# Two attention layers, then attention with linear recurrence and product-key experts

A Trainium2 kernel in raw Bass, and a series of changes to it. Each change is traced through the code, then its result is given.

The kernel builds a list of stages (gemm, norm, split, attend, conv, scan, peer and others) and lets the sync, tensor, scalar and vector engines each walk that list in its own instruction stream. In a gemm stage weight panels arrive by DMA in a ring of two slots (four for the dense panels), the scalar and vector engines split them into high and low parts, the tensor engine multiplies into PSUM banks, and the scalar or vector engine evacuates each output. Each output carries a bank and a running number `ev` per evacuating engine, and `evac`, `out_full`, `hi_ready` and `lo_ready` order the producers and consumers inside a stage. Between stages each compute engine drains and raises its `done` semaphore, and `begin` makes the other engines wait for the counts of the stages before. In the last layer the scalar engine evacuates the eight `lx` chunks, the conv stage turns them into `xc`, and the lru gemm and `dve_scan` read `xc`.

## The inputs

The reference program's inputs, by name, type and shape:

~~~text
x: float32 [1, 256, 2048]
c: float32 [1, 2048]
ctx: float32 [1, 256, 2048]
c_ctx: float32 [2048]
w_ada: float32 [2, 2048, 6144]
b_ada: float32 [2, 6144]
norm_g: float32 [2, 2048]
w_in: float32 [2, 2048, 4672]
q_gain: float32 [2, 128]
k_gain: float32 [2, 128]
cq_gain: float32 [2, 512]
ckv_gain: float32 [2, 512]
w_uq: float32 [2, 512, 1536]
w_ukv: float32 [2, 512, 2048]
w_out: float32 [2, 2048, 2048]
final_g: float32 [2048]
c_2: float32 [1, 2048]
w_ada_2: float32 [1, 2048, 12288]
b_ada_2: float32 [1, 12288]
g_mix_2: float32 [1, 2048]
w_in_2: float32 [1, 2048, 5128]
b_f_2: float32 [1, 8]
conv_w_2: float32 [1, 4, 1024]
conv_b_2: float32 [1, 1024]
lru_w_a_2: float32 [1, 8, 128, 128]
lru_b_a_2: float32 [1, 1024]
lru_w_x_2: float32 [1, 8, 128, 128]
lru_b_x_2: float32 [1, 1024]
lru_lambda_2: float32 [1, 1024]
g_attn_out_2: float32 [1, 1024]
g_lru_out_2: float32 [1, 1024]
w_out_2: float32 [1, 2048, 2048]
g_ffn_2: float32 [1, 2048]
peer_w_q_2: float32 [1, 2048, 2048]
peer_k1_2: float32 [1, 8, 128, 128]
peer_k2_2: float32 [1, 8, 128, 128]
peer_u_2: float32 [1, 16384, 2048]
peer_v_2: float32 [1, 16384, 2048]
g_final_2: float32 [2048]
~~~

## The kernel

This version passes the check below. Parts that the changes do not touch are left out, as marked.

~~~python
from contextlib import ExitStack
import numpy as np
import concourse.bass as bass
from concourse import mybir
F32 = mybir.dt.float32
F32R = mybir.dt.float32r
U32 = mybir.dt.uint32
ALU = mybir.AluOpType
ACT = mybir.ActivationFunctionType
AX_X = mybir.AxisListType.X
P = 128
D = 2048
DC = D // P
S = 256
T2 = 2 * S
DEPTH = 2
EPS = 1e-6
HEADS = 8
KV_HEADS = 2
HD = 128
ROPE_D = 64
RANK = 512
RC = RANK // P
SLOTS = 2
HALVES = 4
TILES = 16
PANEL = TILES * P
GRID_W = 64
THETA = 10000.0
LRU_C = 8.0
TOPK = 16
EARLY = 3
EARLY_STEPS = 2 * TOPK + 10
EARLY_SLOTS = 3
DENSE_SLOTS = 4
N_KEYS = 128
N_EXP = N_KEYS * N_KEYS
NEG = -1e30
CTX, LAT = 0, 1
GQA_SCALE = float(HD) ** -0.5
MLA_SCALE = float(HD + ROPE_D) ** -0.5
COLS = {}
# ... lines 43 to 49 left out
NCOLS = _n
CONSTS = {}
# ... lines 52 to 56 left out
NCONSTS = _n
ADA = [3 * DC] * DEPTH + [6 * DC]
ADA0 = [0, 3 * DC, 6 * DC]
N_ADA = sum(ADA)
X_AFTER = 4
def out_chunk(i):
    return (i + DC // 2) % DC
# ... lines 64 to 73 left out
def build(nc, panels, ada, xin, cvec, cols_d, consts_d, bada_d, bf_d, peer_u, peer_v, out):
    plan = make_plan()
    ctx = ExitStack()
    with ctx:
        def sb(name, shape, dt=F32):
            return ctx.enter_context(nc.sbuf_tensor(name, shape, dt))
        def sem(name):
            return ctx.enter_context(nc.semaphore(name))
        psum = ctx.enter_context(nc.psum_tensor("psum", [P, 8, 512], F32))
        HL = 0
        HALF = DC * T2
        AR = HL + 2 * HALF
        RING = AR + 10752
        WHL = RING + SLOTS * PANEL
        ADAR = WHL + HALVES * PANEL
        CACT = ADAR + 2 * D
# ... lines 90 to 93 left out
        xstore = nc.dram_tensor("xstore", [P, DC * S], F32).ap()
        dots = nc.dram_tensor("dots", [N_EXP * S, 1], F32).ap()
        gstore = nc.dram_tensor("gstore", [P, DC * T2], F32).ap()
# ... lines 97 to 104 left out
        def split_view(name, off, *shape):
            return nc.alloc_sbuf_tensor_at(name, [P] + list(shape), F32R, offset=(base_h if off < AR else base_r) + 4 * off)
# ... lines 107 to 132 left out
        stat = sb("stat", [P, 3, 4])
        def col(name, i=0):
            return cols[:, COLS[name] + i:COLS[name] + i + 1]
        def con(name, w):
            return consts[:, CONSTS[name]:CONSTS[name] + w]
# ... lines 138 to 201 left out
        ada_after = {}
        def stage(kind, **kw):
            st = dict(kind=kind, n0=dict(totals), k=len(stages), **kw)
            stages.append(st)
            return st
        def gemm(first, n, make):
            st = stage("gemm", outs=[], engines=("pe", "act", "dve"))
            for g in range(first, first + n):
                made = make(plan[g], g % SLOTS)
                for j, o in enumerate(made):
                    if "x" in o:
                        o["half"] = totals["half"]
                        totals["half"] += 2
                        split_out.append(o)
                        split_of[g] = o
                    if "store" in o:
                        o["gate"] = totals["gate"]
                        totals["gate"] += 1
                    o.update(g=g, n=totals["out"], bank=totals["out"] % 4, ev=totals[o["eng"]],
                             last=j == len(made) - 1, ada=0)
                    totals["out"] += 1
                    totals[o["eng"]] += 1
                    outs.append(o)
                    st["outs"].append(o)
                if g in ada_after:
                    made[-1]["ada"] = ada_after[g]
                    made[-1]["ada0"] = totals["ada"]
                    totals["ada"] += ada_after[g]
            return st
# ... lines 231 to 248 left out
        def split(x, hi, lo):
            stage("split", x=x, hi=hi, lo=lo, xh=totals["xh"], engines=("act", "dve"))
            totals["xh"] += len(x)
        def add(st, made):
            for o in made:
                o.update(g=None, n=totals["out"], bank=totals["out"] % 4, ev=totals[o["eng"]], last=False, ada=0)
                totals["out"] += 1
                totals[o["eng"]] += 1
                outs.append(o)
                st["outs"].append(o)
        def attend(units):
            st = stage("attend", units=units, engines=("pe", "act", "dve"))
            for u in units:
                u.update(n=totals["unit"], hn=totals["head"])
                totals["unit"] += 1
                totals["head"] += u["last"]
            return st
        rest = N_ADA - 2 * DC
        need = ADA0[2] - 2 * DC
        def spread(first, chunks, weights):
            at = 0.0
            for j, w in enumerate(weights):
                before, at = at, at + w
                ada_after[first + j] = round(chunks * at / sum(weights)) - round(chunks * before / sum(weights))
# ... lines 273 to 276 left out
        X = region(AR, DC, T2)
        for layer in range(DEPTH):
# ... lines 279 to 287 left out
            H = region(HL + HALF, DC, T2)
# ... lines 289 to 361 left out
            def mla_kq(h, q=q, kn=kn, qr=qr, kr=kr):
                half = slice(64 * (h % 2), 64 * (h % 2) + 64)
                return [(q[:, h, :], kn[:, h, :], full), (qr[:, h // 2, :], kr, half)]
            attend(head_units(mla_kq, lambda h, c, vm=vm: vm[:, c, h, :], MLA_SCALE,
                              lambda h, G=G2: G[:, h, lo:T2], lambda h, Y=Y2: Y[:, h, lo:T2]))
            src = "xin" if layer == 0 else "xstore"
            stage("load_x", x=X[:, 8:16, :], src=src, part=1, engines=("sp",))
            split([Y2[:, h, lo:T2] for h in range(8)], [h_hi[:, 8 + h, lo:T2] for h in range(8)],
                  [h_lo[:, 8 + h, lo:T2] for h in range(8)])
            stage("load_x", x=X[:, 0:8, :], src=src, part=0, engines=("sp",))
            def out_proj(p, slot, lo=lo, layer=layer):
                oc = out_chunk(p[2])
                return [dict(x=(h_hi[:, :, lo:T2], h_lo[:, :, lo:T2]), w=T2 - lo,
                             eng="V", part=oc // 8, squares=[X[:, oc, lo:T2]], resid=[(X[:, oc, a:b], (a - lo, b - lo), mod[:, ADA0[layer] + 2 * DC + oc, s:s + 1])
                                             for a, b, s in ((0, S, CTX), (S, T2, LAT)) if a >= lo])]
            summed = gemm(g, DC, out_proj)
            g += DC
            if layer == DEPTH - 1:
                norm([dict(x=[X[:, c, S:T2] for c in range(DC)], w=D, summed=summed, gain=[("final_g", c) for c in range(DC)])])
            stage("store_x", x=X, engines=("sp",))
        X = X[:, :, S:T2]
        H = region(HL + DC * S, DC, S)
# ... lines 384 to 386 left out
        LXW = S + 3
        lx = region(AR + 6144, 8, LXW)
        ly = region(AR + 6144 + 8 * LXW, 8, S)
        fl = region(AR + 6144 + 8 * LXW + 2048, S)
        assert 6144 + 8 * LXW + 2048 + S <= 10752
        B = HL + HALF
        Y = region(B, DC, S)
        xc = region(B + 4096, 8, S)
        ga = region(HL + 4096, 8, S)
        gb = region(HL + 6144, 8, S)
        sel = region(B + 6144, HEADS, P)
        cumq = region(B + 7168, S)
        ncum = region(B + 7424, S)
        halves = dict(hi=[l_hi[:, c, :] for c in range(DC)], lo=[l_lo[:, c, :] for c in range(DC)])
        stage("scale", g="g_mix", gi=0, a=ADA0[2], streams=(LAT,), engines=("dve",))
        norm([dict(x=[X[:, c, :] for c in range(DC)], w=D, y=[H[:, c, :] for c in range(DC)],
                   streams=[(slice(0, S), LAT)], a=ADA0[2], **halves)])
        def in2(p, slot):
            _, kind, i = p
            dst, act = {"q": (q2, ACT.Copy), "k": (k2, ACT.Copy), "v": (v2T, ACT.Copy), "f": (None, ACT.Copy),
                        "lx": (lx, ACT.Copy), "ly": (ly, ACT.Gelu_apprx_tanh)}[kind]
            dst = fl if kind == "f" else lx[:, i, 3:LXW] if kind == "lx" else dst[:, i, :]
            return [dict(x=(l_hi, l_lo), w=S, eng="A", dst=dst, act=act, forget=kind == "lx" and i == 1)]
        st = gemm(g, 41, in2)
        vouts = [o for o in st["outs"] if 16 <= o["g"] - g < 24]
        add(st, [dict(turn=[v2T[:, 4 * b + j, P * t:P * t + P] for j in range(4)], after=vouts, eng="VA"[b],
                      dst=v2[:, t, 4 * b:4 * b + 4, :], view="p (j d) -> p j d", act=ACT.Copy)
                 for t in range(2) for b in range(2)])
        g += 41
        units = []
        for h in range(HEADS):
            for qt in range(2):
                nk = P * (qt + 1)
                units.append(dict(s=[(q2[:, h, qt * P:qt * P + P], k2[:, h, 0:nk])], nk=nk,
                                  v=[v2[:, c, h, :] for c in range(nk // P)], scale=GQA_SCALE, last=qt == 1,
                                  col=qt * P, out=(0, S), gate=None, y=Y[:, h, :], forget=h, qt=qt))
        attend(units)
        stage("conv", engines=("dve",))
        def lru(p, slot):
            res = []
            for n in range(8):
                res.append(dict(groups=[((0, S), [(ring[:, slot, 2 * n, :], xc[:, n, :])]),
                                        ((S, T2), [(ring[:, slot, 2 * n + 1, :], xc[:, n, :])])],
                                eng="A", lru=n))
            return res
        gemm(g, 1, lru)
        g += 1
        stage("scan", engines=("act", "dve"))
        norm([dict(x=[Y[:, i + c, :] for c in range(8)], w=1024, gain=[(gain, c) for c in range(8)],
                   hi=halves["hi"][i:i + 8], lo=halves["lo"][i:i + 8]) for i, gain in ((0, "g_attn"), (8, "g_lru"))])
        X2, H2 = region(AR, DC, S), region(AR + 4096, DC, S)
        stage("load_x", x=X2, src="xstore", part=0, engines=("sp",))
        def out2(p, slot):
            oc = p[2]
            return [dict(x=(l_hi, l_lo), w=S, eng="V", part=0, squares=[X2[:, oc, :]],
                         resid=[(X2[:, oc, :], (0, S), mod[:, ADA0[2] + 2 * DC + oc, LAT:LAT + 1])])]
        summed = gemm(g, DC, out2)
        g += DC
        stage("scale", g="g_ffn", gi=0, a=ADA0[2] + 3 * DC, streams=(LAT,), engines=("dve",))
        norm([dict(x=[X2[:, c, :] for c in range(DC)], w=D, y=[H2[:, c, :] for c in range(DC)],
                   streams=[(slice(0, S), LAT)], a=ADA0[2] + 3 * DC, summed=summed, **halves)])
        pq = region(B, DC, S)
        def pqp(p, slot):
            return [dict(x=(l_hi, l_lo), w=S, eng="A", act=ACT.Copy, dst=pq[:, p[2], :])]
        gemm(g, DC, pqp)
        g += DC
        scores = region(B + 4096, 16, 2 * P)
        def pkeys(p, slot):
            res = []
            for n in range(16):
                t, h = n // 8, n % 8
                res.append(dict(groups=[((P * a, P * a + P), [(pq[:, 2 * h + a, t * P:t * P + P], ring[:, slot, 2 * h + a, :])])
                                        for a in range(2)], eng="VA"[n % 2], dst=scores[:, n, :], act=ACT.Copy))
            return res
        gemm(g, 1, pkeys)
        g += 1
        def extra(made):
            st = stage("gemm", outs=[], engines=("pe", "act", "dve"))
            add(st, made)
            return st
        hx = region(AR + 8192, D)
        extra([dict(turn=[H2[:, 4 * b + j, 0:P] for j in range(4)], eng="VA"[b % 2], act=ACT.Copy,
                    dst=hx[:, 512 * b:512 * b + 512]) for b in range(4)])
        def dense(p, slot):
            return [dict(x=(l_hi, l_lo), w=S, eng="A", act=ACT.Copy,
                         store=dots.rearrange("(e t) o -> e (t o)", t=S)[P * p[2]:P * p[2] + P, :])]
# ... lines 473 to 476 left out
        assert g == len(plan)
        stage("peer", engines=("act", "dve"))
        res = []
        for c2 in range(DC // 2):
            res.append(dict(turn=[yacc[:, t, P * c:P * c + P] for c in (2 * c2, 2 * c2 + 1) for t in range(2)],
                            eng="V", squares=[X2[:, 2 * c2 + i, :] for i in range(2)],
                            resid=[(X2[:, 2 * c2 + i, :], (S * i, S * i + S),
                                             mod[:, ADA0[2] + 5 * DC + 2 * c2 + i, LAT:LAT + 1]) for i in range(2)]))
        summed = extra(res)
        norm([dict(summed=summed, x=[X2[:, c, :] for c in range(DC)], w=D, gain=[("g_final", c) for c in range(DC)])])
        stage("store_out", x=X2, engines=("sp",))
        assert totals["ada"] == N_ADA - DC, totals
        for st in stages:
            if st["kind"] == "norm" and "hi" in st["groups"][0]:
                nxt = next(s_ for s_ in stages[st["k"]:] if s_["kind"] == "gemm")
                st["next"], nxt["norm"] = nxt, st
                if nxt["outs"][0]["half"] % HALVES:
                    for gr in st["groups"]:
                        gr["rt"] = region(WHL + PANEL // 2, 2, T2)
        early = [gr for st in stages if st["kind"] == "norm" for gr in st["groups"] if gr.get("early")]
        def ended(e, k):
            return sum(e in s["engines"] for s in stages[:k])
        def begin(eng, me, st):
            upto = st["norm"]["k"] if me == "pe" and "norm" in st else st["k"]
            for e in ("pe", "act", "dve"):
                if e != me and ended(e, upto):
                    eng.wait_ge(done[e], ended(e, upto))
            n_in = [sum(s["kind"] == "load_x" and s["part"] == i for s in stages[:st["k"]]) for i in range(2)]
            n_out = sum(s["kind"] == "store_x" for s in stages[:st["k"]])
            n_g = sum(s["kind"] == "load_g" for s in stages[:st["k"]])
            for i in range(2):
                if n_in[i] and st["kind"] in ("norm", "mods") and me in ("dve", "act"):
                    eng.wait_ge(x_in[i], 16 * n_in[i])
            if n_g and me == "dve" and st["kind"] == "attend":
                eng.wait_ge(g_in, 16 * n_g)
            if n_out and me != "sp" and st["kind"] == "gemm":
                eng.wait_ge(x_out, 16 * n_out)
        S_BANK, T_BANK, O_BANK = 0, 3, 6
        def bank(n):
            return psum[:, n, :]
        globals()["STAGES"] = stages
        block = ctx.enter_context(nc.Block())
        @block.sync
        def _(sp):
            sp.dma_start(cols[:, :], cols_d).then_inc(const_in, 16)
            sp.dma_start(consts[:, :], consts_d).then_inc(const_in, 16)
            sp.dma_start(bada[:, :], bada_d).then_inc(const_in, 16)
            sp.dma_start(bf[:, :], bf_d).then_inc(const_in, 16)
            last_out = {o["g"]: o["n"] + 1 for o in outs if o["g"] is not None}
            nxt, nout = 0, 0
            def load_u(i):
                s_ = (i - first_u) % DENSE_SLOTS
                sp.dma_start(region(dense_at[s_], PANEL), panels[i]).then_inc(u_in[s_], 16)
            def load_panel(i):
                sp.dma_start(region(RING + (i % SLOTS) * PANEL, PANEL), panels[i]).then_inc(w_in_s[i % SLOTS], 16)
            for st in stages:
                if st["kind"] == "load_x" and st["k"] > 0:
                    begin(sp, "sp", st)
                    if nout:
                        sp.wait_ge(x_out, 16 * nout)
                    src = (xin if st["src"] == "xin" else xstore).rearrange("p (c t) -> p c t", c=DC)
                    c0 = 8 * st["part"]
                    src = src[:, c0:c0 + st["x"].shape[1], :]
                    dst = st["x"] if st["x"].shape[2] == src.shape[2] else st["x"][:, :, S:T2]
                    sp.dma_start(dst, src).then_inc(x_in[st["part"]], 16)
                elif st["kind"] == "load_g":
                    begin(sp, "sp", st)
                    c0, c1 = st["chunks"]
                    n_gates = sum("gate" in o for s_ in stages[:st["k"]] for o in s_.get("outs", ()))
                    for i in range(3):
                        sp.wait_ge(g_out[i], 16 * ((n_gates + 2 - i) // 3))
# ... lines 548 to 559 left out
                elif st["kind"] == "mods":
                    while nxt < DC:
# ... lines 562 to 565 left out
                        if nxt == X_AFTER:
                            sp.dma_start(stages[0]["x"], xin.rearrange("p (c t) -> p c t", c=DC)).then_inc(x_in[0], 16)
                elif st["kind"] == "gemm":
                    gs = [o["g"] for o in st["outs"] if o["g"] is not None]
# ... lines 570 to 588 left out
        NSLOT = 8
        UNITS = 2 * HEADS - EARLY
# ... lines 591 to 594 left out
        def small(*shape, dt=F32):
            v = region(small_at[0], *shape)
            small_at[0] += int(np.prod(shape))
            return v if dt is F32 else v.bitcast(dt)
# ... lines 599 to 669 left out
        def one_unit(s_, n):
            if isinstance(n, int):
                return s_[:, n, :]
            return s_[:, bass.ds(n, 1), :].rearrange("p a b -> p (a b)")
# ... lines 674 to 691 left out
        def pe_output(pe, o, chunks=None):
            if o["n"] >= 4:
                prev = outs[o["n"] - 4]
                pe.wait_ge(evac[prev["eng"]], prev["ev"] + 1)
            if "turn" in o:
                for p_ in o.get("after", []):
                    pe.wait_ge(evac[p_["eng"]], p_["ev"] + 1)
                for j, a in enumerate(o["turn"]):
                    ins = pe.transpose(bank(o["bank"])[:, j * P:j * P + P], a, ident)
# ... lines 701 to 749 left out
            def stats(gr):
                if not gr.get("early") and not gr.get("summed"):
                    pe_stats(pe, gr)
            def swap(gr):
                if gr["sw"] >= 2:
                    pe.wait_ge(roped, gr["sw"] - 1)
                if gr.get("stat", True):
                    pe.wait_ge(normed, gr["ms"] + 1)
                pe.matmul(bank(6 + gr["sw"] % 2)[:, 0:S], con("swap2" if gr["pair"] else "swap", P), gr["rope"],
                          start=True, stop=True).then_inc(swapped, 1)
# ... lines 760 to 781 left out
            def turn(u):
                if u["n"] >= 3:
                    pe.wait_ge(pt_ready, u["n"] - 2)
                pe.wait_ge(p_ready, u["n"] + 1)
                for c in range(u["nk"] // P):
                    ins = pe.transpose(bank(T_BANK + u["n"] % 3)[:, c * P:c * P + P], prob[:, u["n"] % 3, c * P:c * P + P], ident)
                ins.then_inc(t_ready, 1)
# ... lines 789 to 818 left out
        def raw_panel(g):
            if g < first_u:
                return ring[:, g % SLOTS, :, :], w_in_s[g % SLOTS], 16 * (g // SLOTS + 1)
            n, s_ = divmod(g - first_u, DENSE_SLOTS)
            return region(dense_at[s_], TILES, P), u_in[s_], 16 * (n + 1)
# ... lines 824 to 831 left out
        def out_width(o):
            if "x" in o:
                return (0, o["w"])
            return (0, 512) if "turn" in o else (o["groups"][0][0][0], o["groups"][-1][0][1])
# ... lines 836 to 846 left out
        def dve_half(dve, o, i):
            m = o["half"] + i
            dve.wait_ge(hi_ready, m + 1)
            dve.tensor_tensor(w_lo[:, m % HALVES, :, :], raw_panel(o["g"])[0][:, 8 * i:8 * i + 8, :],
                              w_hi[:, m % HALVES, :, :].bitcast(F32), ALU.subtract).then_inc(lo_ready, 1)
        def act_gemm(act, st, chain):
            def part(o, i):
                act_half(act, o, i)
            def taken(o):
# ... lines 856 to 859 left out
                if "sums" in st:
                    act.wait_ge(evac["V"], o["ev"] + 1)
                    for i, x in enumerate(o["squares"]):
                        n = st["sums"]["sq0"] + p_ * len(o["squares"]) + i
# ... lines 864 to 874 left out
                if "lru" in o:
                    n = o["lru"]
                    act.activation(ga[:, n, :], b[:, 0:S], ACT.Sigmoid, bias=col("b_a", n))
                    act.activation(gb[:, n, :], b[:, S:T2], ACT.Sigmoid, bias=col("b_x", n)).then_inc(evac["A"], 1)
                    return
                a0, a1 = out_width(o)
                src = b[:, a0:a1]
                if "store" in o:
                    dst = gate_st[:, o["gate"] % 3, a0:a1]
                    act.activation(dst, src, o["act"]).then_inc(evac["A"], 1)
                    act.wait_ge(evac["A"], o["ev"] + 1)
                    act.dma_start(o["store"], dst).then_inc(g_out[o["gate"] % 3], 16)
                    return
                if "view" in o:
                    src = src.rearrange(o["view"], d=P, **({"i": 2} if " i " in o["view"] else {}))
                act.activation(o["dst"], src, o["act"]).then_inc(evac["A"], 1)
            def taken_early(o):
                taken(o)
                act_early(act, o["n"] - st["outs"][0]["n"])
# ... lines 894 to 898 left out
        def act_split(act, st, chain):
            for x, hi in zip(st["x"], st["hi"]):
                act.activation(hi, x, ACT.Copy).then_inc(xh_ready, 1)
        def dve_split(dve, st, chain):
            for j, (x, hi, lo_) in enumerate(zip(st["x"], st["hi"], st["lo"])):
                dve.wait_ge(xh_ready, st["xh"] + j + 1)
                dve.tensor_tensor(lo_, x, hi.bitcast(F32), ALU.subtract)
        def dve_modulates(c):
            return c % 5 in (1, 3)
        def act_squares(act, gr):
            for j, x in enumerate(gr["x"]):
                n = gr["sq0"] + j
                if n >= 2:
                    act.wait_ge(sq_used, n - 1)
                act.activation(sq[:, n % 2, 0:x.shape[-1]], x, ACT.Square).then_inc(sq_ready, 1)
# ... lines 914 to 929 left out
        def act_norm(act, st, chain):
            act.preload_act_table_set("natural_log_exp_and_others")
            gs = [gr for gr in st["groups"] if gr.get("stat", True)]
            def squares(gr):
                if not gr.get("early") and not gr.get("summed"):
                    act_squares(act, gr)
            def root(gr):
                if not gr.get("early"):
                    act_root(act, gr, chain)
# ... lines 939 to 946 left out
            for gr in gs:
# ... lines 948 to 950 left out
                def rounded(c):
                    if "streams" in gr and not dve_modulates(c):
                        act.wait_ge(modulated, gr["md"] + sum(not dve_modulates(i) for i in range(c + 1)))
                    act.activation(gr["hi"][c], ys[c], ACT.Copy).then_inc(xh_ready, 1)
                for c, y in enumerate(ys):
# ... lines 956 to 980 left out
            def copy(u):
                act.wait_ge(t_ready, u["n"] + 1)
                if u["n"] >= 2:
                    act.wait_ge(o_ready, u["n"] - 1)
                act.activation(probT[:, u["n"] % 2, 0:u["nk"]], bank(T_BANK + u["n"] % 3)[:, 0:u["nk"]], ACT.Copy).then_inc(pt_ready, 1)
# ... lines 986 to 1001 left out
        def act_scan(act, st, chain):
            act.wait_ge(la_ready, 1)
            act.activation(lru_e, ga, ACT.Exp)
            act.activation(lru_t, ga, ACT.Tanh).then_inc(th_ready, 1)
            act.wait_ge(bt_ready, 1)
            act.activation(lru_t, lru_t, ACT.Sqrt, scale=-1.0).then_inc(bs_ready, 1)
        def act_wexp(act, n):
            act.wait_ge(vs_ready, n + 1)
            act.activation(vexp[:, :], vs[:, :], ACT.Exp, bias=nvs[:, 0:1], accum_out=nvs[:, 1:2]).then_inc(wexp_ready, 1)
        def early_row(step, first):
            a, b = divmod(step - first, 5)
            return 4 * a + b if 0 <= a < TOPK // 4 and b < 4 else None
        def act_early(act, k_):
            n, step = divmod(k_, EARLY_STEPS)
            if n < EARLY and step == 1:
                act_wexp(act, n)
            if n < EARLY and step == 21:
                act.wait_ge(early_used, 2 * TOPK * n + TOPK)
                act.activation(gel16[:, :], act16[:, n % 2, :], ACT.Gelu_apprx_tanh).then_inc(gelu_ready, 1)
        def dve_early(dve, k_, chain):
# ... lines 1022 to 1040 left out
            if j is not None:
# ... lines 1042 to 1044 left out
                dve.scalar_tensor_tensor(yacc[:, 0, :], early_rows[:, r % EARLY_SLOTS, :], coef[:, j:j + 1], yacc[:, 0, :],
                                         ALU.mult, ALU.add).then_inc(early_used, 1)
        def act_peer(act, st, chain):
            def gelu(i, par):
                act.wait_ge(act_in[par], (i - par) * (8 * TOPK) + 16 * TOPK)
                act.wait_ge(coef_ready, i + EARLY)
                act.activation(gel16[:, :], act16[:, par, :], ACT.Gelu_apprx_tanh).then_inc(gelu_ready, 1)
# ... lines 1052 to 1062 left out
        def _(act):
            link = [0]
            def chain(ins):
                link[0] += 1
                ins.then_inc(act_link, 1)
                act.wait_ge(act_link, link[0])
# ... lines 1069 to 1074 left out
            act.activation(sc[:, :, :].rearrange("p a b -> p (a b)"), cols[:, COLS["cvec"]:COLS["cvec"] + 2 * DC],
                           ACT.Silu).then_inc(sc_ready, 1)
            for st in stages:
                if "act" in st["engines"]:
                    begin(act, "act", st)
                    {"gemm": act_gemm, "norm": act_norm, "mods": act_mods, "attend": act_attend, "scan": act_scan, "split": act_split,
                     "peer": act_peer}[st["kind"]](act, st, chain)
                    act.drain().then_inc(done["act"], 1)
        def ada_chunk(dve, n, chain):
# ... lines 1084 to 1086 left out
            for v_, m in ((0, CTX), (1, LAT)) if a < ADA0[2] else ((0, LAT),):
                chain(dve.tensor_tensor_reduce(junk[:, :], w, cact[:, v_, :], 1.0, 0.0, ALU.mult, ALU.add,
                                               mod[:, a, m:m + 1]))
            ns = slice(0, 2) if a < ADA0[2] else slice(1, 2)
            dve.tensor_scalar(mod[:, a, ns], mod[:, a, ns], bada[:, a:a + 1], None, ALU.add).then_inc(ada_used, 1)
        def dve_mods(dve, st, chain):
            for a in range(st["chunks"]):
                ada_chunk(dve, a, chain)
            dve.wait_ge(adak_col, 1)
            dve.tensor_tensor(mod[:, DC:2 * DC, :], bank(6)[:, 0:2 * DC].rearrange("p (c s) -> p c s", s=2),
                              bada[:, DC:2 * DC].unsqueeze(2).broadcast_to([P, DC, 2]), ALU.add)
        def dve_scale(dve, st, chain):
            a, gc = st["a"] + DC, COLS[st["g"]] + st["gi"]
            for v_ in st["streams"]:
                dve.scalar_tensor_tensor(scl[:, :, v_], mod[:, a:a + DC, v_], 1.0, cols[:, gc:gc + DC], ALU.add, ALU.mult)
        def dve_gemm(dve, st, chain):
            def part(o, i):
                dve_half(dve, o, i)
            def taken(o):
                if o["eng"] == "V":
                    dve.wait_ge(out_full, o["n"] + 1)
                    b = bank(o["bank"])
                    if "resid" in o:
                        if "part" in o:
                            n_in = sum(s_["kind"] == "load_x" and s_["part"] == o["part"] for s_ in stages[:st["k"]])
                            dve.wait_ge(x_in[o["part"]], 16 * n_in)
                        for x, (a0, a1), gate in o["resid"]:
                            ins = dve.scalar_tensor_tensor(x, b[:, a0:a1], gate, x, ALU.mult, ALU.add)
                    else:
                        a0, a1 = out_width(o)
                        src = b[:, a0:a1]
                        if "view" in o:
                            src = src.rearrange(o["view"], d=P, **({"i": 2} if " i " in o["view"] else {}))
                        ins = dve.tensor_copy(o["dst"], src)
                    ins.then_inc(evac["V"], 1)
                if o.get("forget"):
                    dve.wait_ge(evac["A"], o["ev"])
                    dve_forget(dve, st, chain)
                p_ = o["n"] - st["outs"][0]["n"]
                if p_ < len(st.get("split", ())):
                    x, hi, lo_, n = st["split"][p_]
                    dve.wait_ge(xh_ready, n + 1)
                    dve.tensor_tensor(lo_, x, hi.bitcast(F32), ALU.subtract)
                for j in range(o["ada"]):
                    ada_chunk(dve, o["ada0"] + j, chain)
            def taken_early(o):
                taken(o)
                dve_early(dve, o["n"] - st["outs"][0]["n"], chain)
            if st.get("early"):
                chain(dve.memset(yacc, 0.0))
            paced(st, part, taken_early if st.get("early") else taken)
        def dve_norm(dve, st, chain):
            gs = st["groups"]
            LAG = 4
            def remainder(gr, j):
                dve.wait_ge(xh_ready, gr["xh"] + j + 1)
                dve.tensor_tensor(gr["lo"][j], gr.get("y", gr["x"])[j], gr["hi"][j].bitcast(F32),
                                  ALU.subtract).then_inc(xl_ready, 1)
            def scale(gr):
                dve.wait_ge(rinv_ready, gr["ms"] + 1)
                r = gr.get("rt", rt)[:, gr["ms"] % 2, 0:gr["x"][0].shape[-1]]
                for j, x in enumerate(gr["x"]):
                    if "y" in gr:
                        ins = dve.tensor_tensor(gr["y"][j], x, r, ALU.mult)
                        if dve_modulates(j):
                            chain(ins)
                            for s_, v_ in gr["streams"]:
                                ins = dve.tensor_scalar(gr["y"][j][:, s_], gr["y"][j][:, s_], scl[:, j, v_:v_ + 1],
                                                        mod[:, gr["a"] + j, v_:v_ + 1], ALU.mult, ALU.add)
                    else:
                        ins = dve.scalar_tensor_tensor(x, x, col(*gr["gain"][j]), r, ALU.mult, ALU.mult)
                    if "hi" in gr:
                        ins.then_inc(xn_ready, 1)
                        if j in (1, 3) and gr is gs[0] and "next" in st:
                            dve_half(dve, st["next"]["outs"][0], j // 2)
                        if j >= LAG:
# ... lines 1163 to 1179 left out
            for i in range(len(gs) + 2):
                if i < len(gs) and gs[i].get("stat", True):
                    scale(gs[i])
                if i >= 2 and "rope" in gs[i - 2]:
                    if gs[i - 2].get("stat", True):
                        dve.wait_ge(normed, gs[i - 2]["ms"] + 1)
                    rotate(gs[i - 2])
        def dve_attend(dve, st, chain):
            us = st["units"]
            def maximum(u):
                sv = stat[:, u["n"] % 3, :]
                dve.wait_ge(s_ready, u["n"] + 1)
                chain(dve.reduce_max(sv[:, 0:1], bank(S_BANK + u["n"] % 3)[:, 0:u["nk"]], AX_X))
                dve.tensor_scalar(sv[:, 1:2], sv[:, 0:1], -u["scale"], None, ALU.mult).then_inc(max_ready, 1)
            def normalise(u):
                sv, p = stat[:, u["n"] % 3, :], prob[:, u["n"] % 3, 0:u["nk"]]
                dve.wait_ge(exp_ready, u["n"] + 1)
                chain(dve.reciprocal(sv[:, 3:4], sv[:, 2:3]))
                dve.tensor_scalar(p, p, sv[:, 3:4], None, ALU.mult).then_inc(p_ready, 1)
            def take(u):
                dve.wait_ge(o_ready, u["n"] + 1)
                o = bank(O_BANK + u["hn"] % 2)[:, u["out"][0]:u["out"][1]]
                if u["gate"] is None:
                    dve.tensor_copy(u["y"], o).then_inc(o_used, 1)
                else:
                    dve.tensor_tensor(u["y"], o, u["gate"], ALU.mult).then_inc(o_used, 1)
            for i in range(len(us) + 4):
                if i < len(us):
                    maximum(us[i])
                if 1 <= i <= len(us):
                    normalise(us[i - 1])
                if i >= 4 and us[i - 4]["last"]:
                    take(us[i - 4])
        def dve_forget(dve, st, chain):
            z = fl[0:HEADS, :]
            chain(dve.tensor_scalar(z, z, bf[:, :], None, ALU.add))
            dve.tensor_scalar(fm[:, :], z, 0.0, None, ALU.min).then_inc(fz_ready, 1)
            chain(dve.memset(sq[0:HEADS, 1, 0:S], 1.0))
            dve.tensor_copy(sel[0:HEADS, :, :], ident[0:HEADS, 0:HEADS].unsqueeze(2).broadcast_to([HEADS, HEADS, P]))
            dve.wait_ge(fl_ready, 1)
            chain(dve.tensor_tensor(fm[:, :], fm[:, :], sq[0:HEADS, 0, 0:S], ALU.subtract))
            chain(dve.tensor_tensor_scan(fm[:, :], sq[0:HEADS, 1, 0:S], fm[:, :], 0.0, ALU.mult, ALU.add))
            dve.tensor_scalar(cumq[0:HEADS, :], fm[:, :], 1.0 / GQA_SCALE, None, ALU.mult)
            dve.tensor_scalar(ncum[0:HEADS, :], fm[:, :], -1.0 / GQA_SCALE, None, ALU.mult)
            lt = lam_t[:, 1, :]
            chain(dve.tensor_scalar(lt, cols[:, COLS["lam"]:COLS["lam"] + 8], -1.0, 0.0, ALU.mult, ALU.max))
            dve.wait_ge(lam_ready, 1)
            chain(dve.tensor_tensor(lt, lt, lam_t[:, 0, :], ALU.add))
            dve.tensor_scalar(lt, lt, -LRU_C, None, ALU.mult)
        def dve_conv(dve, st, chain):
            chain(dve.memset(lx[:, :, 0:3], 0.0))
            for n in range(8):
                ins = dve.tensor_scalar(xc[:, n, :], lx[:, n, 0:S], col("conv_w", n), col("conv_b", n), ALU.mult, ALU.add)
            for j in range(1, 4):
                chain(ins)
                for n in range(8):
                    ins = dve.scalar_tensor_tensor(xc[:, n, :], lx[:, n, j:j + S], col("conv_w", 8 * j + n), xc[:, n, :],
                                                   ALU.mult, ALU.add)
        def dve_scan(dve, st, chain):
            for n in range(8):
                ins = dve.tensor_scalar(ga[:, n, :], ga[:, n, :], lam_t[:, 1, n:n + 1], None, ALU.mult)
            ins.then_inc(la_ready, 1)
            chain(dve.tensor_tensor(lru_x, gb, xc, ALU.mult))
            dve.wait_ge(th_ready, 1)
            chain(dve.tensor_tensor(gb, lru_e, lru_e, ALU.mult))
            dve.scalar_tensor_tensor(lru_t, gb, 1.0, lru_t, ALU.add, ALU.mult).then_inc(bt_ready, 1)
            dve.wait_ge(bs_ready, 1)
            chain(dve.tensor_tensor(lru_x, lru_x, lru_t, ALU.mult))
            for n in range(8):
                ins = dve.tensor_tensor_scan(gb[:, n, :], lru_e[:, n, :], lru_x[:, n, :], 0.0, ALU.mult, ALU.add)
            chain(ins)
            dve.tensor_tensor(Y[:, 8:16, :], gb, ly, ALU.mult)
        def top16(dve, link, s, sb_, v, ix):
            dve.sem_inc(held_dve, 1)
            link(dve.max(v[:, 0:8], s))
            dve.sem_inc(held_dve, 1)
            dve.max_index(ix[:, 0:8], v[:, 0:8], s)
            link(dve.match_replace(sb_, v[:, 0:8], s, -3e38))
            dve.sem_inc(held_dve, 1)
# ... lines 1259 to 1261 left out
        def choose_keys(dve, n, link):
            dve.tensor_copy(tok[:, :], one_unit(tokens, n))
            link(dve.tensor_copy(s12[:, :, :].rearrange("p a b -> p (a b)"), one_unit(scores, n)))
            for a in range(2):
                link(top16(dve, link, s12[:, a, :], s12b[:, a, :], v16[:, a, :], i16[:, a, :]))
        def choose_experts(dve, n, par, link):
            dve.tensor_copy(i16f[:, :, :], i16[:, :, :])
            link(dve.tensor_tensor(cand[:, :].rearrange("p (a b) -> p a b", a=TOPK),
                                   v16[:, 0, :].unsqueeze(2).broadcast_to([P, TOPK, TOPK]),
                                   v16[:, 1, :].unsqueeze(1).broadcast_to([P, TOPK, TOPK]), ALU.add))
            link(top16(dve, link, cand[:, :], candb[:, :], vs[:, :], ic[:, :]))
            dve.tensor_scalar(nvs[:, 0:1], vs[:, 0:1], -1.0, None, ALU.mult).then_inc(vs_ready, 1)
# ... lines 1274 to 1289 left out
        def choose(dve, n, par, link):
            choose_keys(dve, n, link)
            choose_experts(dve, n, par, link)
        def dve_peer(dve, st, chain):
            STEPS = 25
            def unit(n, par, t, more):
                count = [0]
                def link(ins):
                    count[0] += 1
                    ins.then_inc(peer_link, 1)
                    dve.wait_ge(peer_link, n * STEPS + count[0])
# ... lines 1301 to 1303 left out
                dve.wait_ge(gelu_ready, n + (EARLY + 1))
                if not more:
                    dve.wait_ge(row_used, n * TOPK)
                dve.tensor_tensor(coef[:, :], gel16[:, :], wgt[:, par, :], ALU.mult).then_inc(coef_ready, 1)
                dve.wait_ge(coef_ready, n + (EARLY + 1))
                for j in range(TOPK):
# ... lines 1310 to 1312 left out
                    dve.scalar_tensor_tensor(yacc[:, t, :], rows[:, j % NSLOT, :], coef[:, j:j + 1], yacc[:, t, :],
                                             ALU.mult, ALU.add).then_inc(row_used, 1)
            choose(dve, EARLY, 0, chain)
            first = HEADS - EARLY
# ... lines 1317 to 1320 left out
            with dve.Fori(first // 2, (UNITS - 3) // 2) as i:
                for k_ in (1, 2):
                    unit(i * 2 + k_, k_ % 2, 1, True)
            unit(UNITS - 2, 1, 1, True)
            unit(UNITS - 1, 0, 1, False)
        @block.vector
        def _(dve):
            link = [0]
            def chain(ins):
                link[0] += 1
                ins.then_inc(dve_link, 1)
                dve.wait_ge(dve_link, link[0])
            dve.memset(ones[:, :], 1.0).then_inc(setup_done, 1)
            dve.memset(eps_t[:, :], EPS).then_inc(setup_done, 1)
            dve.memset(one_t[:, :], 1.0).then_inc(setup_done, 1)
            dve.wait_ge(const_in, 64)
            dve.wait_ge(cvec_ready, 1)
            for st in stages:
                if "dve" in st["engines"]:
                    begin(dve, "dve", st)
                    {"mods": dve_mods, "scale": dve_scale, "gemm": dve_gemm, "norm": dve_norm, "attend": dve_attend,
                     "conv": dve_conv, "scan": dve_scan, "peer": dve_peer,
                     "split": dve_split}[st["kind"]](dve, st, chain)
                    dve.drain().then_inc(done["dve"], 1)
def _panel(w, oc):
    k = w.shape[0]
    return w[:, oc * P:oc * P + P].reshape(k // P, P, P).transpose(1, 0, 2)
def _rope_tables(dim):
    rows = S // GRID_W
    row = np.repeat(np.arange(rows, dtype=np.float32), GRID_W)
    col = np.tile(np.arange(GRID_W, dtype=np.float32), rows)
    nf = dim // 4
    inv = (np.float32(THETA) ** (-np.arange(nf, dtype=np.float32) / np.float32(nf))).astype(np.float32)
    ang = np.concatenate([row[:, None] * inv[None], col[:, None] * inv[None]], axis=-1).astype(np.float32)
    c, s_ = np.cos(ang).T, np.sin(ang).T
    reps = P // dim
    return np.tile(np.concatenate([c, c]), (reps, 1)), np.tile(np.concatenate([-s_, s_]), (reps, 1))
def _consts():
    m = np.zeros((P, NCONSTS), np.float32)
    def put(name, a):
        m[:, CONSTS[name]:CONSTS[name] + a.shape[1]] = a
    c, s_ = _rope_tables(HD)
    put("cos", c), put("sin", s_)
# ... lines 1364 to 1372 left out
    put("iota", np.tile(np.arange(TOPK, dtype=np.float32), (P, 1)))
    return m
def _arrays(i):
# ... lines 1376 to 1405 left out
    part = {"q": w[:, 0:1024], "k": w[:, 1024:2048], "v": w[:, 2048:3072], "f": np.tile(w[:, 3072:3080], (1, 16)),
# ... lines 1407 to 1435 left out
def kernel(**inputs):
# ... lines 1437 to 1440 left out
    for name, a in _arrays(inputs).items():
        a = np.ascontiguousarray(a)
        arrays[f"in_{name}_dram"] = a
        args.append(nc.dram_tensor(f"in_{name}_dram", a.shape, mybir.dt.from_np(a.dtype), kind="ExternalInput").ap())
    out = nc.dram_tensor("out_0_dram", (P, DC * S), F32, kind="ExternalOutput").ap()
# ... lines 1446 to 1450 left out
~~~

## The check

Each version is built for the chip and then run in the instruction-level simulator with its race detector on. The run must end, and the outputs must be finite and agree with the reference within bounds. A version can fail by a data race (a PSUM bank conflict among them), a semaphore race, a deadlock, NaN or inf, wrong values, a read of memory that it has not written, or a refusal by the build. The simulator fills memory that was never written with NaN and refuses most reads of bytes that still belong to an earlier tile.

## Change 1, to the kernel above

This one passes the check and is taken as given; a later change starts from it.

~~~diff
--- before.py
+++ after.py
@@ -406,7 +406,8 @@
             dst, act = {"q": (q2, ACT.Copy), "k": (k2, ACT.Copy), "v": (v2T, ACT.Copy), "f": (None, ACT.Copy),
                         "lx": (lx, ACT.Copy), "ly": (ly, ACT.Gelu_apprx_tanh)}[kind]
             dst = fl if kind == "f" else lx[:, i, 3:LXW] if kind == "lx" else dst[:, i, :]
-            return [dict(x=(l_hi, l_lo), w=S, eng="A", dst=dst, act=act, forget=kind == "lx" and i == 1)]
+            return [dict(x=(l_hi, l_lo), w=S, eng="A", dst=dst, act=act, forget=kind == "lx" and i == 1,
+                         conv=i if kind == "lx" else None)]
         st = gemm(g, 41, in2)
         vouts = [o for o in st["outs"] if 16 <= o["g"] - g < 24]
         add(st, [dict(turn=[v2T[:, 4 * b + j, P * t:P * t + P] for j in range(4)], after=vouts, eng="VA"[b],
@@ -421,7 +422,6 @@
                                   v=[v2[:, c, h, :] for c in range(nk // P)], scale=GQA_SCALE, last=qt == 1,
                                   col=qt * P, out=(0, S), gate=None, y=Y[:, h, :], forget=h, qt=qt))
         attend(units)
-        stage("conv", engines=("dve",))
         def lru(p, slot):
             res = []
             for n in range(8):
@@ -1122,6 +1122,11 @@
                 if o.get("forget"):
                     dve.wait_ge(evac["A"], o["ev"])
                     dve_forget(dve, st, chain)
+                if o.get("conv") == 0:
+                    chain(dve.memset(lx[:, :, 0:3], 0.0))
+                if o.get("conv") is not None:
+                    dve.wait_ge(evac["A"], o["ev"] + 1)
+                    dve_conv(dve, o["conv"], chain)
                 p_ = o["n"] - st["outs"][0]["n"]
                 if p_ < len(st.get("split", ())):
                     x, hi, lo_, n = st["split"][p_]
@@ -1226,15 +1231,11 @@
             dve.wait_ge(lam_ready, 1)
             chain(dve.tensor_tensor(lt, lt, lam_t[:, 0, :], ALU.add))
             dve.tensor_scalar(lt, lt, -LRU_C, None, ALU.mult)
-        def dve_conv(dve, st, chain):
-            chain(dve.memset(lx[:, :, 0:3], 0.0))
-            for n in range(8):
-                ins = dve.tensor_scalar(xc[:, n, :], lx[:, n, 0:S], col("conv_w", n), col("conv_b", n), ALU.mult, ALU.add)
+        def dve_conv(dve, n, chain):
+            chain(dve.tensor_scalar(xc[:, n, :], lx[:, n, 0:S], col("conv_w", n), col("conv_b", n), ALU.mult, ALU.add))
             for j in range(1, 4):
-                chain(ins)
-                for n in range(8):
-                    ins = dve.scalar_tensor_tensor(xc[:, n, :], lx[:, n, j:j + S], col("conv_w", 8 * j + n), xc[:, n, :],
-                                                   ALU.mult, ALU.add)
+                chain(dve.scalar_tensor_tensor(xc[:, n, :], lx[:, n, j:j + S], col("conv_w", 8 * j + n), xc[:, n, :],
+                                               ALU.mult, ALU.add))
         def dve_scan(dve, st, chain):
             for n in range(8):
                 ins = dve.tensor_scalar(ga[:, n, :], ga[:, n, :], lam_t[:, 1, n:n + 1], None, ALU.mult)
~~~

## Change 2, to the kernel above

~~~diff
--- before.py
+++ after.py
@@ -421,7 +421,6 @@
                                   v=[v2[:, c, h, :] for c in range(nk // P)], scale=GQA_SCALE, last=qt == 1,
                                   col=qt * P, out=(0, S), gate=None, y=Y[:, h, :], forget=h, qt=qt))
         attend(units)
-        stage("conv", engines=("dve",))
         def lru(p, slot):
             res = []
             for n in range(8):
~~~

The change deletes the line that creates the conv stage between the attend stage and the lru gemm, and leaves `dve_conv` and its dispatch entry in place. Two things are to be checked: whether `xc` holds the convolution of `lx` when the lru matmuls and `dve_scan` read it, and whether the `done["dve"]` counts that `begin` waits for still match the stages that the vector engine runs.

`dve_conv` is the only printed writer of `xc`, and the deleted line is the only printed `stage` call of kind "conv", so the dispatch never reaches it. HL is 0 and HALF is 16 × 512 = 8192 words, so `xc = region(B + 4096, 8, S)` is words 12288 to 14335. In the two layers `H = region(HL + HALF, DC, T2)` covers words 8192 to 16383, and `split_view` lays separate tensors over the space below `AR`. The lru gemm is the first reader: for n from 0 to 7 both groups take `xc[:, n, :]` as a matmul operand. It reads bytes that nothing has written as `xc` and that still belong to earlier work.

`ended` counts over the same `stages` list that the vector block walks, and each stage there with "dve" among its engines gives one `done["dve"]` increment. The stage is missing from both, so the counts match and nothing holds the tensor engine back. `dve_scan` also reads `xc`, in `chain(dve.tensor_tensor(lru_x, gb, xc, ALU.mult))`, but only after the gemm has met the unwritten bytes.

Verdict: it reads memory that it has not written, or goes out of bounds.

Result: the version read memory that it had not written, or went out of bounds.

~~~text
RuntimeError: Attempt to read data for sbuf tensor memh (id: 6) accessed memory that's potentially conflicting with
  - h_lo_50 (line 106, 
~~~

## Change 3, to the kernel above

This one passes the check and is taken as given; a later change starts from it.

~~~diff
--- before.py
+++ after.py
@@ -1122,6 +1122,11 @@
                 if o.get("forget"):
                     dve.wait_ge(evac["A"], o["ev"])
                     dve_forget(dve, st, chain)
+                if o.get("conv") == 0:
+                    chain(dve.memset(lx[:, :, 0:3], 0.0))
+                if o.get("conv") is not None:
+                    dve.wait_ge(evac["A"], o["ev"] + 1)
+                    dve_conv(dve, o["conv"], chain)
                 p_ = o["n"] - st["outs"][0]["n"]
                 if p_ < len(st.get("split", ())):
                     x, hi, lo_, n = st["split"][p_]
~~~

## Change 4, on top of change 1

~~~diff
--- before.py
+++ after.py
@@ -1127,6 +1127,9 @@
                 if o.get("conv") is not None:
                     dve.wait_ge(evac["A"], o["ev"] + 1)
                     dve_conv(dve, o["conv"], chain)
+                if o.get("forget"):
+                    dve.wait_ge(evac["A"], o["ev"])
+                    dve_forget(dve, st, chain)
                 p_ = o["n"] - st["outs"][0]["n"]
                 if p_ < len(st.get("split", ())):
                     x, hi, lo_, n = st["split"][p_]
@@ -1340,7 +1343,7 @@
                 if "dve" in st["engines"]:
                     begin(dve, "dve", st)
                     {"mods": dve_mods, "scale": dve_scale, "gemm": dve_gemm, "norm": dve_norm, "attend": dve_attend,
-                     "conv": dve_conv, "scan": dve_scan, "peer": dve_peer,
+                     "scan": dve_scan, "peer": dve_peer,
                      "split": dve_split}[st["kind"]](dve, st, chain)
                     dve.drain().then_inc(done["dve"], 1)
 def _panel(w, oc):
~~~

The change adds a second `dve_forget` call after the per-chunk convolution, keeps the earlier call, and removes the "conv" entry from the vector engine's dispatch. Two things are to be checked: whether `fl` has `bf` added exactly once in the values that reach `cumq` and `ncum`, and whether `fz_ready` and `fl_ready` order every vector-engine access to `fl` and `sq` against the scalar engine's.

For the lx output with i == 1 the vector engine now runs `dve_forget` twice. `z` is a view of `fl[0:HEADS, :]`, and `chain(dve.tensor_scalar(z, z, bf[:, :], None, ALU.add))` works in place, while no line between the calls restores `fl`. The first call leaves z + bf and the second z + 2·bf. `fm` is then formed anew as min(z + 2·bf, 0), lowered by `sq[0:HEADS, 0, 0:S]`, scanned over 256 positions, and written over `cumq` and `ncum`. Wherever z is negative enough, each position is off by `bf`, and the scan adds these errors up. `bf` is added twice in the values that remain.

`fz_ready` goes to 2, while the second `dve.wait_ge(fl_ready, 1)` passes at once, because the first call already needed that count. The first call's wait therefore precedes every write of the second, so the accesses stay ordered. But `sq[0:HEADS, 0, 0:S]` was complete before the second `fz_ready`, so it still belongs to z + bf. The `lt` lines restart from `cols` and repeat the same value. Attention receives wrong decay sums.

Verdict: it gives wrong values.

Result: the version gave wrong values.

~~~text
output 0 (1, 256, 2048): relative error 4.421e-02 (under 2e-2 is asked for); farthest at (0, 42, 394): 0.8627498745918274 for 2.1878418922424316
~~~

## Change 5, on top of change 3

~~~diff
--- before.py
+++ after.py
@@ -406,7 +406,8 @@
             dst, act = {"q": (q2, ACT.Copy), "k": (k2, ACT.Copy), "v": (v2T, ACT.Copy), "f": (None, ACT.Copy),
                         "lx": (lx, ACT.Copy), "ly": (ly, ACT.Gelu_apprx_tanh)}[kind]
             dst = fl if kind == "f" else lx[:, i, 3:LXW] if kind == "lx" else dst[:, i, :]
-            return [dict(x=(l_hi, l_lo), w=S, eng="A", dst=dst, act=act, forget=kind == "lx" and i == 1)]
+            return [dict(x=(l_hi, l_lo), w=S, eng="A", dst=dst, act=act, forget=kind == "lx" and i == 1,
+                         conv=i if kind == "lx" else None)]
         st = gemm(g, 41, in2)
         vouts = [o for o in st["outs"] if 16 <= o["g"] - g < 24]
         add(st, [dict(turn=[v2T[:, 4 * b + j, P * t:P * t + P] for j in range(4)], after=vouts, eng="VA"[b],
@@ -421,7 +422,6 @@
                                   v=[v2[:, c, h, :] for c in range(nk // P)], scale=GQA_SCALE, last=qt == 1,
                                   col=qt * P, out=(0, S), gate=None, y=Y[:, h, :], forget=h, qt=qt))
         attend(units)
-        stage("conv", engines=("dve",))
         def lru(p, slot):
             res = []
             for n in range(8):
@@ -1344,7 +1344,7 @@
                 if "dve" in st["engines"]:
                     begin(dve, "dve", st)
                     {"mods": dve_mods, "scale": dve_scale, "gemm": dve_gemm, "norm": dve_norm, "attend": dve_attend,
-                     "conv": dve_conv, "scan": dve_scan, "peer": dve_peer,
+                     "scan": dve_scan, "peer": dve_peer,
                      "split": dve_split}[st["kind"]](dve, st, chain)
                     dve.drain().then_inc(done["dve"], 1)
 def _panel(w, oc):
~~~

The change gives each lx output its "conv" index and removes the conv stage and its dispatch entry, so the eight-chunk `dve_conv` is called from `taken` for every lx output. Two things are to be checked: whether `xc` after the last call holds the convolution of all eight finished chunks, and whether every `lx` chunk that a call reads is covered by its `evac["A"]` wait.

`dve_conv` still has the loops `for n in range(8)` and never uses its second parameter, so each of the eight calls starts every `xc[:, n, :]` afresh from `lx[:, n, 0:S]`. The scalar queue is strict FIFO and an increment attached to an engine instruction fires on its completion, as the Trainium skill's PSUM page states. A count of `o["ev"] + 1` thus covers this evacuation and all earlier ones. The lx output taken last waits for all eight chunks, and its call leaves a complete `xc`.

The scalar engine writes chunk i in `act.activation(o["dst"], src, o["act"]).then_inc(evac["A"], 1)`, with `lx[:, i, 3:LXW]` as the target. The call for chunk 1 waits for chunk 1's count, then reads chunks 0 to 7. With the chunks taken in index order, chunk 2 has a later count, which this call does not wait for, so the read of `lx[:, 2, 0:S]` and the write of `lx[:, 2, 3:LXW]` overlap on 253 columns with no order between the engines. On a chip the last call would overwrite the early results; the unordered access itself is what the race detector rejects.

Verdict: it fails with a data race.

Result: the version failed with a data race.

~~~text
RaceCondition: Single-core race (core 0)
READ(memr) without proper synchronization with prior op WRITE(memr) which is Activation instruction #898, but this READ is only synchronized with Activation instructions through #895.
Prior Instruction I-22525 : ACT Activation wait:S[out_full]>=194 out=[dt.float32@memr_set+6665:[[31232, 128], [1, 256]]] in=[dt.float32@psum_set+512:[[4096, 128], [1, 256]], 0, 1, 0] func=ActivationFunctionType.Copy  update:S[evac_act]++1
[cut]
~~~
